# Kernel head, low-rank gate, last value projection and final normalisation: loads deferred, the gate matmul moved to split float32r, two value strips merged, and the closing norm shortened

A Trainium2 kernel in Tile, reviewed for correctness before it was run.

## The reference

~~~python
import jax, jax.numpy as jnp
from jax import lax
import numpy as np
D_MODEL = 2048
BATCH = 1
SEQ = 256
DEPTH = 2
D_MIX = D_MODEL
GLA_HEADS = 4
GLA_DV = D_MIX // 2 // GLA_HEADS
GLA_DK = GLA_DV // 2
GLA_GATE_RANK = 16
GLA_TAU = 16.0
GLA_CHUNK = 64
RET_HEADS = 4
RET_DV = D_MIX // 2 // RET_HEADS
RET_DK = RET_DV
RET_CHUNK = 64
ROPE_BASE = 10000.0
D_FF = 4 * D_MODEL
EPS = 1e-6
MAX_POS_OFFSET = 1024
GLA_QK = GLA_HEADS * GLA_DK
GLA_V = GLA_HEADS * GLA_DV
RET_QK = RET_HEADS * RET_DK
RET_V = RET_HEADS * RET_DV
D_IN_PROJ = 2 * GLA_QK + 2 * GLA_V + GLA_GATE_RANK + 2 * RET_QK + 2 * RET_V
kernel_name = "hybrid_gla_retention_sqrelu"
def _split_points():
    widths = [GLA_QK, GLA_QK, GLA_V, GLA_V, GLA_GATE_RANK, RET_QK, RET_QK, RET_V, RET_V]
    pts, acc = [], 0
    for w in widths[:-1]:
        acc += w
        pts.append(acc)
    return pts
def rms_norm(x, g):
    xf = x.astype(jnp.float32)
    y = xf * lax.rsqrt(jnp.mean(xf * xf, axis=-1, keepdims=True) + EPS)
    return (y * g.astype(jnp.float32)).astype(x.dtype)
def head_rms_norm(o, n_heads, g):
    b, s, _ = o.shape
    of = o.astype(jnp.float32).reshape(b, s, n_heads, -1)
    y = of * lax.rsqrt(jnp.mean(of * of, axis=-1, keepdims=True) + EPS)
    return y.reshape(b, s, -1) * g.astype(jnp.float32)
def head_group_norm(o, n_heads, g, beta):
    b, s, _ = o.shape
    of = o.astype(jnp.float32).reshape(b, s, n_heads, -1)
    mu = jnp.mean(of, axis=-1, keepdims=True)
    c = of - mu
    y = c * lax.rsqrt(jnp.mean(c * c, axis=-1, keepdims=True) + EPS)
    return y.reshape(b, s, -1) * g.astype(jnp.float32) + beta.astype(jnp.float32)
def to_chunks(t, n_heads, chunk):
    b, s, _ = t.shape
    return t.reshape(b, s // chunk, chunk, n_heads, -1).transpose(0, 3, 1, 2, 4)
def from_chunks(t):
    b, h, n, c, d = t.shape
    return t.transpose(0, 2, 3, 1, 4).reshape(b, n * c, h * d)
def chunk_state_scan(decay, local):
    def step(s, inp):
        d, u = inp
        return d[..., None] * s + u, s
    s0 = jnp.zeros_like(local[:, :, 0])
    _, states = lax.scan(step, s0, (jnp.moveaxis(decay, 2, 0), jnp.moveaxis(local, 2, 0)))
    return jnp.moveaxis(states, 0, 2)
def gla_mixer(q, k, v, log_a):
    c = GLA_CHUNK
    q = to_chunks(q, GLA_HEADS, c) * (GLA_DK ** -0.5)
    k = to_chunks(k, GLA_HEADS, c)
    v = to_chunks(v, GLA_HEADS, c)
    g = to_chunks(log_a.astype(jnp.float32), GLA_HEADS, c)
    b = jnp.cumsum(g, axis=3)
    b_last = b[:, :, :, -1:, :]
    q_dec = q * jnp.exp(b)
    k_dec = k * jnp.exp(-b)
    k_tail = k * jnp.exp(b_last - b)
    causal = jnp.tril(jnp.ones((c, c), dtype=bool))
    scores = jnp.where(causal, jnp.einsum('bhnik,bhnjk->bhnij', q_dec, k_dec), 0.0)
    o_intra = jnp.einsum('bhnij,bhnjv->bhniv', scores, v)
    local = jnp.einsum('bhnjk,bhnjv->bhnkv', k_tail, v)
    states = chunk_state_scan(jnp.exp(b_last[:, :, :, 0, :]), local)
    o_inter = jnp.einsum('bhnik,bhnkv->bhniv', q_dec, states)
    return from_chunks(o_intra + o_inter)
def apply_rotary(t, cos, sin):
    half = t.shape[-1] // 2
    t1, t2 = t[..., :half], t[..., half:]
    return jnp.concatenate([t1 * cos - t2 * sin, t2 * cos + t1 * sin], axis=-1)
def retention_mixer(q, k, v, cos, sin):
    c = RET_CHUNK
    bsz, s, _ = q.shape
    q = apply_rotary(q.reshape(bsz, s, RET_HEADS, RET_DK), cos, sin).reshape(bsz, s, -1)
    k = apply_rotary(k.reshape(bsz, s, RET_HEADS, RET_DK), cos, sin).reshape(bsz, s, -1)
    q = to_chunks(q, RET_HEADS, c)
    k = to_chunks(k, RET_HEADS, c) * (RET_DK ** -0.5)
    v = to_chunks(v, RET_HEADS, c)
    n_chunks = q.shape[2]
    heads = jnp.arange(RET_HEADS, dtype=jnp.float32)
    log_gamma = jnp.log1p(-(2.0 ** (-5.0 - heads)))
    idx = jnp.arange(c, dtype=jnp.float32)
    rel = idx[:, None] - idx[None, :]
    decay_mask = jnp.where(rel >= 0.0,
                           jnp.exp(log_gamma[:, None, None] * jnp.maximum(rel, 0.0)), 0.0)
    scores = jnp.einsum('bhnid,bhnjd->bhnij', q, k) * decay_mask[None, :, None]
    o_intra = jnp.einsum('bhnij,bhnjv->bhniv', scores, v)
    inner = jnp.exp(log_gamma[:, None] * (idx[None, :] + 1.0))
    tail = jnp.exp(log_gamma[:, None] * (c - 1.0 - idx[None, :]))
    local = jnp.einsum('bhnjd,bhnjv->bhndv', k * tail[None, :, None, :, None], v)
    chunk_decay = jnp.broadcast_to(jnp.exp(log_gamma * c)[None, :, None, None],
                                   (bsz, RET_HEADS, n_chunks, RET_DK))
    states = chunk_state_scan(chunk_decay, local)
    o_inter = jnp.einsum('bhnid,bhndv->bhniv', q, states) * inner[None, :, None, :, None]
    return from_chunks(o_intra + o_inter)
def setup_inputs(seed: int = 0) -> dict:
    key = jax.random.key(seed)
    ks = jax.random.split(key, 16)
    f32 = jnp.float32
    x = jax.random.normal(ks[0], (BATCH, SEQ, D_MODEL), f32)
    offsets = jax.random.randint(ks[1], (BATCH, 1), 0, MAX_POS_OFFSET, dtype=jnp.int32)
    positions = offsets + jnp.arange(SEQ, dtype=jnp.int32)[None, :]
    def gain(k, n):
        return 1.0 + 0.02 * jax.random.normal(k, (DEPTH, n), f32)
    return {
        "x": x,
        "positions": positions,
        "attn_norm": gain(ks[2], D_MODEL),
        "w_in": jax.random.normal(ks[3], (DEPTH, D_MODEL, D_IN_PROJ), f32) * D_MODEL ** -0.5,
        "gla_gate_up": jax.random.normal(ks[4], (DEPTH, GLA_GATE_RANK, GLA_QK), f32) * GLA_GATE_RANK ** -0.5,
        "gla_gate_bias": 0.1 * jax.random.normal(ks[5], (DEPTH, GLA_QK), f32),
        "gla_out_norm": gain(ks[6], GLA_V),
        "ret_norm_gain": gain(ks[7], RET_V),
        "ret_norm_bias": 0.02 * jax.random.normal(ks[8], (DEPTH, RET_V), f32),
        "w_out": jax.random.normal(ks[9], (DEPTH, D_MIX, D_MODEL), f32) * D_MIX ** -0.5,
        "mlp_norm": gain(ks[10], D_MODEL),
        "w_up": jax.random.normal(ks[11], (DEPTH, D_MODEL, D_FF), f32) * D_MODEL ** -0.5,
        "w_down": jax.random.normal(ks[12], (DEPTH, D_FF, D_MODEL), f32) * D_FF ** -0.5,
        "final_norm": 1.0 + 0.02 * jax.random.normal(ks[13], (D_MODEL,), f32),
    }
def reference(x, positions, attn_norm, w_in, gla_gate_up, gla_gate_bias, gla_out_norm,
              ret_norm_gain, ret_norm_bias, w_out, mlp_norm, w_up, w_down, final_norm):
    inv_freq = ROPE_BASE ** (-jnp.arange(0, RET_DK, 2, dtype=jnp.float32) / RET_DK)
    ang = positions.astype(jnp.float32)[..., None] * inv_freq
    cos = jnp.cos(ang)[:, :, None, :]
    sin = jnp.sin(ang)[:, :, None, :]
    split_pts = _split_points()
    for l in range(DEPTH):
        h = rms_norm(x, attn_norm[l])
        proj = h @ w_in[l]
        gq, gk, gv, gg, gr, rq, rk, rv, rg = jnp.split(proj, split_pts, axis=-1)
        log_a = jax.nn.log_sigmoid((gr @ gla_gate_up[l] + gla_gate_bias[l]).astype(jnp.float32)) / GLA_TAU
        o_gla = gla_mixer(gq, gk, gv, log_a)
        o_gla = head_rms_norm(o_gla, GLA_HEADS, gla_out_norm[l]) * jax.nn.silu(gg.astype(jnp.float32))
        o_ret = retention_mixer(rq, rk, rv, cos, sin)
        o_ret = head_group_norm(o_ret, RET_HEADS, ret_norm_gain[l], ret_norm_bias[l]) * jax.nn.silu(rg.astype(jnp.float32))
        mix = jnp.concatenate([o_gla, o_ret], axis=-1).astype(x.dtype)
        x = x + mix @ w_out[l]
        h = rms_norm(x, mlp_norm[l])
        x = x + jnp.square(jax.nn.relu(h @ w_up[l])) @ w_down[l]
    return rms_norm(x, final_norm)
_drawn_inputs = setup_inputs
def setup_inputs(seed=0):
    import zlib
    import numpy as np
    out = dict(_drawn_inputs(seed))
    spreads = {}
    factors = {'gla_out_norm': 16.832,
     'ret_norm_gain': 17.141,
     'ret_norm_bias': 17.105,
     'final_norm': 21.565,
     'mlp_norm': 4.134}
    for name, (base, spread) in spreads.items():
        noise = np.random.default_rng([zlib.crc32(name.encode()), seed]).standard_normal(out[name].shape)
        drawn = base * np.exp(spread * noise) if base else spread * noise
        out[name] = __import__('jax').numpy.asarray(drawn.astype(out[name].dtype))
    for name, factor in factors.items():
        out[name] = (out[name] * factor).astype(out[name].dtype)
    return out
~~~

## The kernel before

This version passed the check below.

~~~python
from contextlib import ExitStack
from functools import partial
import numpy as np
import concourse.bass as bass
import concourse.tile as tile
from concourse import mybir
from concourse._compat import with_exitstack
F32 = mybir.dt.float32
F32R = mybir.dt.float32r
I32 = mybir.dt.int32
AF = mybir.ActivationFunctionType
ALU = mybir.AluOpType
PSUM = bass.MemoryType.PSUM
P = 128
D = 2048
S = 256
DEPTH = 2
KT = D // P
NT = S // P
H = 4
DV = 256
GDK = 128
RANK = 16
CH = 64
DFF = 4 * D
FB = 16
NFB = DFF // P // FB
EPS = 1e-6
VS = DV + RANK
WW = 2 * DV
WP = 1024
GLA_Q, GLA_K, GLA_V, GLA_G = 0, 512, 1024, 2048
GLA_R = 3072
RET_Q, RET_K, RET_V, RET_G = 3088, 4112, 5136, 6160
def w_in_plan():
    def v(g, h):
        return ("v", g, h, (GLA_V if g == "g" else RET_V) + h * DV, DV)
    def gate(g, h):
        return ("g", g, h, (GLA_G if g == "g" else RET_G) + h * DV, DV)
    def wide(*parts):
        return [("w", parts, None, None, None)]
    def gla(h):
        return [("t", "g", "k0", h, GLA_K + h * GDK), ("t", "g", "q0", h, GLA_Q + h * GDK)]
    def ret(h):
        return [("t", "r", f"{n}{i}", h, o + h * DV + i * P) for n, o in (("k", RET_K), ("q", RET_Q))
                for i in range(2)]
    plan = []
    for h in range(H):
        if h:
            plan += ret(h) + wide(v("r", h), gate("r", h))
        else:
            plan += ret(h) + wide(v("r", h), ("a", "g", None, GLA_R, RANK)) + wide(gate("r", h))
    for h in range(H - 2):
        plan += gla(h) + wide(v("g", h), gate("g", h))
    a, b = H - 2, H - 1
    return plan + gla(a) + gla(b) + (wide(gate("g", a), gate("g", b)) + wide(v("g", a))
                                       + wide(v("g", b)))
def wide_plan():
    return [(parts, sum(p[4] for p in parts)) for what, parts, *_ in w_in_plan() if what == "w"]
NFIRST = 4
SC, OU = 3, 6
AHEAD = 2
NC = 4
SW = D // NC
X_AT = {0: (0, 1), 1: (2,), 2: (3, 4), 4: (5, 6, 7)}
MIX_ORDER = list(range(8, 16)) + list(range(8))
C_DM, C_TRI, C_ID, C_MSK, C_ONE, C_N = 0, 1024, 1152, 1280, 1536, 1537
N_ATT, N_MLP, N_GLA, N_INV, N_N = 0, 32, 64, 80, 81
TWO_PI = 2.0 * np.pi
PI1 = 6.28125
PI2 = float(np.float32(np.round((TWO_PI - PI1) * 2**21) / 2**21))
PI3 = float(np.float32(TWO_PI - PI1 - PI2))
PI_F = float(np.nextafter(np.float32(np.pi), np.float32(0)))
MAGIC = 12582912.0
def wides_before(i, n):
    return sum(c == n for _, c in wide_plan()[:i])
def constants():
    c = np.zeros((P, C_N), np.float32)
    p = np.arange(P)[:, None]
    i = np.arange(S)[None, :]
    for h in range(H):
        lg = np.float64(np.log1p(-(np.float32(2.0) ** np.float32(-5 - h)), dtype=np.float32))
        m = np.where(i >= p, np.exp(lg * np.maximum(i - p, 0)), 0.0) / 16.0
        c[:, C_DM + h * S:C_DM + (h + 1) * S] = m
    j = np.arange(P)[None, :]
    c[:, C_TRI:C_TRI + P] = np.where((p <= j) & (p // CH == j // CH), 1.0 / 16.0, 0.0)
    c[:, C_ID:C_ID + P] = np.eye(P)
    c[:, C_ONE] = 1.0
    c[:, C_MSK:C_MSK + S] = i >= p
    return c
@with_exitstack
def hybrid_kernel(ctx: ExitStack, tc: tile.TileContext, xT, positions, w_first, w_in_t, w_in_w, w_in_v0, w_in_n,
                  w_out, w_up, w_down, gate_up, norms, rows, gain, x_tok, consts, out):
    nc = tc.nc
    pool = lambda name, bufs, **kw: ctx.enter_context(tc.tile_pool(name=name, bufs=bufs, **kw))
    cp = pool("const", 1)
    rawp = pool("raw", 3)
    hip = pool("hi", 4)
    lop = pool("lo", 4)
    zp = pool("z", 32)
    tp = pool("tmp", 10)
    hp = pool("head", 11)
    mp = pool("mix", 2)
    sp = pool("small", 4)
    accp = pool("acc", 4, space=PSUM)
    mxp = pool("mx", 4, space=PSUM)
    V, A, G, T = nc.vector, nc.scalar, nc.gpsimd, nc.tensor
    xt = cp.tile([P, NT, D], F32, name="xt")
    cst = cp.tile([P, C_N], F32, name="cst")
    nrm = cp.tile([P, N_N], F32, name="nrm")
    nc.scalar.dma_start(out=nrm, in_=norms)
    A.preload_act_table_set("trig_and_small")
    pos = tp.tile([P, S], F32, tag="t", name="pos").bitcast(I32)
    wup = cp.tile([RANK + 1, DEPTH, H * GDK], F32, name="wup")
    dm = lambda h: cst[:, C_DM + h * S:C_DM + (h + 1) * S]
    tri = cst[:, C_TRI:C_TRI + P]
    ident = cst[:, C_ID:C_ID + P]
    ones = cst[:, C_ONE:C_ONE + 1]
    msk = cst[:, C_MSK:C_MSK + S].bitcast(I32)
    def tmp(name):
        return tp.tile([P, S], F32, tag="t", name=name)
    def head(name, n=S):
        return hp.tile([P, S], F32, tag="h", name=name)[:, :n]
    def tt(out, a, b, op, e=None):
        return (e or V).tensor_tensor(out=out, in0=a, in1=b, op=op)
    def stt(out, a, s, b, op0, op1):
        return V.scalar_tensor_tensor(out=out, in0=a, scalar=s, in1=b, op0=op0, op1=op1)
    trig = cp.tile([P, 2, S], F32, name="trig")
    sin, cos = trig[:, 0, :], trig[:, 1, :]
    def rotary_angles():
        rnd = tmp("rnd")
        V.tensor_copy(out=sin, in_=pos)
        V.tensor_scalar(out=sin, in0=sin, scalar1=nrm[:, N_INV:N_INV + 1], scalar2=None, op0=ALU.mult)
        V.tensor_scalar(out=rnd, in0=sin, scalar1=1.0 / TWO_PI, scalar2=MAGIC, op0=ALU.mult, op1=ALU.add)
        V.tensor_scalar(out=rnd, in0=rnd, scalar1=MAGIC, scalar2=None, op0=ALU.subtract)
        for c in (PI1, PI2, PI3):
            stt(sin, rnd, -c, sin, ALU.mult, ALU.add)
        V.tensor_scalar(out=sin, in0=sin, scalar1=PI_F, scalar2=-PI_F, op0=ALU.min, op1=ALU.max)
        stt(cos, sin, -1.0, sin, ALU.mult, ALU.max)
        V.tensor_scalar(out=cos, in0=cos, scalar1=-1.0, scalar2=float(np.pi / 2), op0=ALU.mult, op1=ALU.add)
    def rotary_tables():
        A.activation(out=trig, in_=trig, func=AF.Sin)
        tc.keep_in_program_order(A.preload_act_table_set("natural_log_exp_and_others"))
    def w_pieces():
        yield w_first[0], 2
        yield w_first[1], 1
        for i in range(2, KT // 2, 2):
            yield w_first[i:i + 2].rearrange("i p c -> p i c"), 2
        ti, vi = 0, 0
        for l in range(DEPTH):
            for n, (what, *_) in enumerate(w_in_plan()):
                if what == "w":
                    n = wide_plan()[vi][1]
                    src = w_in_v0[l] if n == VS else (w_in_w if n == WW else w_in_n)[l, wides_before(vi, n)]
                    for u in range(src.shape[0]):
                        yield src[u], 2
                    vi = (vi + 1) % len(wide_plan())
                elif l or n >= NFIRST:
                    yield w_in_t[ti], 2
                    ti += 1
            for c in range(NC):
                for u in range(4):
                    yield w_out[l, c, u], 2
            for b in range(NFB):
                for f in range(FB):
                    yield w_up[l, b * FB + f], 2
                for c in range(NC):
                    for u in range(4):
                        yield w_down[l, b, c, u], 2
    def split(raw):
        n = raw.shape[1]
        hi = hip.tile([P, WP], F32R, tag="hi", name="hi")
        lo = lop.tile([P, WP], F32R, tag="lo", name="lo")
        A.copy(out=hi[:, :n], in_=raw)
        tt(lo[:, :n], raw, hi[:, :n].bitcast(F32), ALU.subtract)
        return hi, lo
    def split_pieces():
        for src, parts in w_pieces():
            raw = rawp.tile([P, 2 * WP], F32, tag="raw", name="raw")
            n = int(np.prod(src.shape[1:]))
            dst = raw[:, :n]
            if len(src.shape) == 3:
                dst = dst.rearrange("p (i c) -> p i c", i=src.shape[1])
            nc.sync.dma_start(out=dst, in_=src)
            for u in range(parts):
                yield split(raw[:, u * (n // parts):(u + 1) * (n // parts)])
    stream, ahead = split_pieces(), []
    def take(n=AHEAD, peek=False):
        while len(ahead) <= n:
            ahead.append(next(stream, None))
        return None if peek else ahead.pop(0)
    def mm3(acc, hi, lo, js, zs, k):
        ws = [slice(j * P, (j + 1) * P) for j in js]
        for i in range(2):
            T.matmul(acc, hi[:, ws[i]], zs[i], start=(k + i == 0), stop=False)
        for i in range(2):
            T.matmul(acc[:, :S], lo[:, ws[i]], zs[i][:, :S], start=False, stop=(k + i == KT - 1))
    def new_acc():
        return accp.tile([P, 512], F32, tag="acc", name="acc")
    def mat(zs):
        acc = new_acc()
        for u in range(2):
            hi, lo = take()
            for kk in range(0, 8, 2):
                mm3(acc, hi, lo, (kk, kk + 1), zs[8 * u + kk:8 * u + kk + 2], 8 * u + kk)
        return acc
    def mat_pair(zs, between):
        accs = [new_acc(), new_acc()]
        def mm(m, w, ks):
            for k in ks[::2]:
                mm3(accs[m], *w, (k % 8, k % 8 + 1), zs[k:k + 2], k)
        mm(0, take(), range(8))
        w = take()
        between()
        mm(0, w, range(8, 12))
        mm(1, take(), range(8))
        mm(0, w, range(12, 16))
        mm(1, take(), range(8, 16))
        return accs
    def strip(zs, order, done, kept=1, every=2):
        ps = [new_acc() for t in range(NT)]
        left = []
        def mm(u, t, hi, lo):
            for kk in range(2):
                z, ks = zs[order[2 * u + kk]], slice(kk * SW, (kk + 1) * SW)
                zh, zl = z[:, t * P:(t + 1) * P], z[:, S + t * P:S + (t + 1) * P]
                T.matmul(ps[t], zh, hi[:, ks], start=(u + kk == 0), stop=False)
                T.matmul(ps[t], zh, lo[:, ks], start=False, stop=False)
                T.matmul(ps[t], zl, hi[:, ks], start=False, stop=(2 * u + kk == KT - 1))
        for u in range(KT // 2):
            w = take(AHEAD if u < KT // 2 - kept else min(AHEAD, kept - 1))
            if u < KT // 2 - kept:
                for t in range(NT):
                    mm(u, t, *w)
                if u % every == every - 1:
                    step()
            else:
                left.append((u, *w))
        for t in range(NT):
            for u, hi, lo in left:
                mm(u, t, hi, lo)
            done(t, ps[t])
    def mats(zs, before, done):
        accs = [new_acc() for _ in range(NFIRST)]
        for i in range(KT // 2):
            before(i)
            if i == 0:
                for kk in range(2):
                    hi, lo = take(0)
                    for m in range(NFIRST):
                        T.matmul(accs[m], hi[:, m * P:(m + 1) * P], zs[kk], start=(kk == 0), stop=False)
                    for m in range(NFIRST):
                        T.matmul(accs[m][:, :S], lo[:, m * P:(m + 1) * P], zs[kk][:, :S], start=False, stop=False)
                continue
            hi, lo = take(min(i, AHEAD))
            for m in range(NFIRST):
                mm3(accs[m], hi, lo, (m, NFIRST + m), zs[2 * i:2 * i + 2], 2 * i)
                if i == KT // 2 - 1:
                    done(m, accs[m])
    def total(acc):
        r = tmp("right")
        A.copy(out=r, in_=acc[:, S:])
        a = tmp("sum")
        tt(a, acc[:, :S], r, ALU.add)
        return a
    def ztile():
        return zp.tile([P, 2 * S], F32R, tag="z", name="z")
    def to_z(src, gain=None):
        z = ztile()
        if gain is None:
            A.copy(out=z[:, :S], in_=src)
            tt(z[:, S:], src, z[:, :S].bitcast(F32), ALU.subtract)
        else:
            A.activation(out=z[:, :S], in_=src, func=AF.Copy, scale=gain)
            stt(z[:, S:], src, gain, z[:, :S].bitcast(F32), ALU.mult, ALU.subtract)
        return z
    def rsqrt(v, n, y, e=G):
        t = sp.tile([P, 4], F32, tag="rs_t", name="rs_t")
        V.tensor_scalar(out=t[:, :n].bitcast(I32), in0=v.bitcast(I32), scalar1=1, scalar2=None,
                        op0=ALU.logical_shift_right)
        V.tensor_scalar(out=y[:, :n].bitcast(I32), in0=t[:, :n].bitcast(I32), scalar1=-1.0,
                        scalar2=float(0x5F3759DF), op0=ALU.mult, op1=ALU.add)
        for _ in range(3):
            tt(t[:, :n], y[:, :n], y[:, :n], ALU.mult, e)
            if e is V:
                stt(t[:, :n], t[:, :n], -0.5, v, ALU.mult, ALU.mult)
                stt(y[:, :n], t[:, :n], 1.5, y[:, :n], ALU.add, ALU.mult)
            else:
                tt(t[:, :n], t[:, :n], v, ALU.mult, e)
                e.tensor_scalar(out=t[:, :n], in0=t[:, :n], scalar1=-0.5, scalar2=1.5, op0=ALU.mult, op1=ALU.add)
                tt(y[:, :n], y[:, :n], t[:, :n], ALU.mult, e)
    class Norm:
        def __init__(self, col):
            self.col, self.z, self.R = col, [None] * KT, None
            self.sq = sp.tile([P, NT, NC], F32, tag="sq", name="sq", bufs=2)
            self.r = cp.tile([P, NT], F32, tag="r_tok", name="r_tok", bufs=2)
        def spread(self):
            ps = mxp.tile([P, 512], F32, tag="mx", name="ps_R")
            for t in range(NT):
                T.matmul(ps[:, t * P:(t + 1) * P], self.r[:, t:t + 1].broadcast_to([P, P]), ident,
                         start=True, stop=True)
            R = cp.tile([P, S], F32, tag="R", name="R", bufs=2)
            A.copy(out=R, in_=ps[:, :S])
            self.R = R
        def square(self, c, t, ps):
            A.activation(out=ps, in_=xt[:, t, c * SW:(c + 1) * SW], func=AF.Square,
                         accum_out=self.sq[:, t, c:c + 1])
        def transpose(self, c):
            for k in range(c * SW // P, (c + 1) * SW // P, 2):
                pt = mxp.tile([P, 2, S], F32, tag="mx", name="ps_x")
                for i in range(2):
                    for t in range(NT):
                        T.transpose(pt[:, i, t * P:(t + 1) * P], xt[:, t, (k + i) * P:(k + i + 1) * P], ident)
                for i in range(2):
                    f = self.col + k + i
                    self.z[k + i] = to_z(pt[:, i, :], nrm[:, f:f + 1])
        def scale(self, e=G, ts=slice(0, NT)):
            n = ts.stop - ts.start
            v = sp.tile([P, NT], F32, tag="rv", name="rv")
            V.tensor_reduce(out=v[:, :n], in_=self.sq[:, ts, :], axis=mybir.AxisListType.X, op=ALU.add)
            V.tensor_scalar(out=v[:, :n], in0=v[:, :n], scalar1=1.0 / D, scalar2=EPS, op0=ALU.mult, op1=ALU.add)
            rsqrt(v[:, :n], n, self.r[:, ts], e)
    pending, now = [], [0]
    def after(n, fn, *args):
        pending.append((now[0] + n, fn, args))
    def step():
        now[0] += 1
        for p in [p for p in pending if p[0] <= now[0]]:
            pending.remove(p)
            p[1](*p[2])
    s_sb = [cp.tile([P, S + P], F32, name=f"s_{i}") for i in range(2)]
    for a in s_sb:
        G.memset(a, 0.0)
    def parts(s):
        hi = mp.tile([P, S + P], F32R, tag="s_hi", name="s_hi", bufs=2)
        lo = mp.tile([P, S + P], F32R, tag="s_lo", name="s_lo", bufs=2)
        A.copy(out=hi, in_=s)
        tt(lo, s, hi.bitcast(F32), ALU.subtract)
        return hi, lo
    def load_x(a, b):
        nc.sync.dma_start(out=x[:, a:b, :], in_=xT[:, a:b, :])
    norm = Norm(N_ATT)
    first, xs = [], {}
    def load_x(j):
        xs[j] = ztile().bitcast(F32)
        nc.sync.dma_start(out=xs[j].rearrange("p (k s) -> p k s", k=2), in_=xT[:, 2 * j:2 * j + 2, :])
    def begin(i):
        for j in X_AT.get(i, ()):
            load_x(j)
            if i + j == 0:
                take(0, True)
        if i == 2:
            nc.sync.dma_start(out=pos, in_=positions.broadcast_to([P, S]))
        if i == 7:
            nc.sync.dma_start(out=cst, in_=consts)
            nc.sync.dma_start(out=wup, in_=gate_up)
            nc.sync.dma_start(out=xt, in_=x_tok)
        for k in (2 * i, 2 * i + 1):
            f = norm.col + k
            norm.z[k] = to_z(xs[i][:, k % 2 * S:(k % 2 + 1) * S], nrm[:, f:f + 1])
    def squares(cs):
        for c in cs:
            for t in range(NT):
                norm.square(c, t, ztile().bitcast(F32))
    def finish(norm, t):
        norm.scale(V, slice(t, t + 1))
        for i, (a, b) in enumerate(((0, 512), (512, 1024), (1024, 1536), (1536, 2048))):
            xc = xt[:, t, a:b]
            if i % 2:
                A.activation(out=xc, in_=xc, func=AF.Copy, scale=norm.r[:, t:t + 1])
            else:
                V.tensor_scalar(out=xc, in0=xc, scalar1=norm.r[:, t:t + 1], scalar2=None, op0=ALU.mult)
            nc.sync.dma_start(out=out[:, t, a:b], in_=xc)
    mats(norm.z, begin, lambda m, acc: first.append(total(acc)))
    for l in range(DEPTH):
        z_att = norm.z
        mix = [None] * KT
        st = {}
        now[0] = 0
        row = cp.tile([P, 2, H, DV], F32, tag="row", name="row")
        nc.sync.dma_start(out=row.rearrange("p a h c -> p (a h c)"), in_=rows[l:l + 1].broadcast_to([P, 2 * H * DV]))
        cosR = mp.tile([P, S], F32, tag="cosR", name="cosR", bufs=1)
        sinR = mp.tile([P, S], F32, tag="sinR", name="sinR", bufs=1)
        late = []
        def with_R(fn, *args):
            if norm.R is None:
                late.append((fn, args))
            else:
                fn(*args)
        def spread():
            norm.spread()
            tt(cosR, cos, norm.R, ALU.mult)
            tt(sinR, sin, norm.R, ALU.mult)
            for fn, args in late:
                fn(*args)
        def wide(parts, last):
            n = sum(p[4] for p in parts)
            if last:
                ps = [mxp.tile([P, 512], F32, tag="mx", name=f"ps_v{t}") for t in range(NT)]
            else:
                ps = [new_acc() for t in range(NT)]
            kp = 4 if n == DV else 2
            for u in range(KT // kp):
                hi, lo = take()
                for kk in range(kp):
                    k = u * kp + kk
                    ks = slice(kk * n, (kk + 1) * n)
                    for t in range(NT):
                        zh = z_att[k][:, t * P:(t + 1) * P]
                        zl = z_att[k][:, S + t * P:S + (t + 1) * P]
                        T.matmul(ps[t][:, :n], zh, hi[:, ks], start=(k == 0), stop=False)
                        T.matmul(ps[t][:, :n], zh, lo[:, ks], start=False, stop=False)
                        T.matmul(ps[t][:, :n], zl, hi[:, ks], start=False, stop=(k == KT - 1))
                if u % 2 and u < KT // kp - 1:
                    step()
            c = 0
            for kind, g, h, _, w in parts:
                {"v": values, "a": low_rank, "g": silu_gate}[kind](g, h, [a[:, c:c + w] for a in ps])
                c += w
        def low_rank(g, h, ps):
            gr = sp.tile([P, NT, RANK], F32, tag="gr", name="gr", bufs=1)
            for t in range(NT):
                A.activation(out=gr[:, t, :], in_=ps[t], func=AF.Copy, scale=norm.r[:, t:t + 1])
            after(2, gates_t, gr)
        def values(g, h, ps):
            vh = mp.tile([P, NT, DV], F32R, tag="vh", name="vh", bufs=2)
            vl = mp.tile([P, NT, DV], F32R, tag="vl", name="vl", bufs=2)
            for t in range(NT):
                rt = norm.r[:, t:t + 1]
                A.activation(out=vh[:, t, :], in_=ps[t], func=AF.Copy, scale=rt)
                stt(vl[:, t, :], ps[t], rt, vh[:, t, :].bitcast(F32), ALU.mult, ALU.subtract)
            after(2, st[g, h].update, {"v": (vh, vl)})
        def gates_t(gr):
            grT = head("grT")[:RANK + 1, :]
            V.memset(grT, 1.0)
            pt = mxp.tile([P, 512], F32, tag="mx", name="ps_gr")
            for t in range(NT):
                T.transpose(pt[:RANK, t * P:(t + 1) * P], gr[:, t, :], ident)
            V.tensor_copy(out=grT[:RANK, :], in_=pt[:RANK, :S])
            after(2, gates, grT)
        def gates(grT):
            la = []
            for t in range(NT):
                pz = mxp.tile([P, 512], F32, tag="mx", name="ps_z")
                T.matmul(pz, grT[:, t * P:(t + 1) * P], wup[:, l, :], start=True, stop=True)
                a = mp.tile([P, 512], F32, tag="la", name="la", bufs=2)
                for i in range(2):
                    cs = slice(i * S, (i + 1) * S)
                    e = tmp("ge")
                    A.activation(out=e, in_=pz[:, cs], func=AF.Abs)
                    A.activation(out=e, in_=e, func=AF.Exp, scale=-1.0)
                    A.activation(out=e, in_=e, func=AF.Ln, bias=1.0)
                    stt(a[:, cs], pz[:, cs], 0.0, e, ALU.min, ALU.subtract)
                la.append(a)
            st["la"] = la
        def silu_gate(g, h, ps):
            sg = mp.tile([P, NT, DV], F32, tag="sg", name="sg", bufs=2)
            for t in range(NT):
                rt = norm.r[:, t:t + 1]
                gt = tmp("g")
                A.activation(out=gt, in_=ps[t], func=AF.Copy, scale=rt)
                e = tmp("ge")
                A.activation(out=e, in_=gt, func=AF.Exp, scale=-1.0)
                after(1 + t, silu_half, g, h, sg, t, gt, e)
        def silu_half(g, h, sg, t, gt, e):
            V.tensor_scalar(out=e, in0=e, scalar1=1.0, scalar2=None, op0=ALU.add)
            V.reciprocal(out=e, in_=e)
            tt(sg[:, t, :], gt, e, ALU.mult)
            if t == NT - 1:
                st.setdefault((g, h), {})["sg"] = sg
        def gla_decay(h):
            pb = mxp.tile([P, 512], F32, tag="mx", name="ps_b")
            for t in range(NT):
                T.matmul(pb[:, t * P:(t + 1) * P], st["la"][t][:, h * GDK:(h + 1) * GDK], tri, start=True, stop=True)
            bl = sp.tile([P, 4], F32, tag="bl", name="bl")
            V.tensor_copy(out=bl, in_=pb[:, CH - 1:S:CH])
            eb = head("eb")
            enb = head("enb")
            et = head("et", 3 * CH)
            A.activation(out=eb, in_=pb[:, :S], func=AF.Exp)
            A.activation(out=enb, in_=pb[:, :S], func=AF.Exp, scale=-1.0)
            for c in range(3):
                A.activation(out=et[:, c * CH:(c + 1) * CH], in_=pb[:, c * CH:(c + 1) * CH], func=AF.Exp,
                             scale=-1.0, bias=bl[:, c:c + 1])
            st["g", h].update(eb=eb, enb=enb, et=et)
        def gla_k(h, a):
            d = st["g", h]
            kr = tmp("kr")
            tt(kr, a, norm.R, ALU.mult)
            d["kd"] = head("kd")
            d["kt"] = kt = head("kt", 3 * CH)
            d["kx"] = kx = head("kx", 2 * CH)
            tt(d["kd"], kr, d["enb"], ALU.mult)
            tt(kt, kr[:, :3 * CH], d["et"], ALU.mult)
            V.tensor_scalar(out=kx[:, :CH], in0=kt[:, :CH], scalar1=d["eb"][:, 2 * CH - 1:2 * CH], scalar2=None,
                            op0=ALU.mult)
            V.tensor_copy(out=kx[:, CH:], in_=kt[:, CH:2 * CH])
        def gla_q(h, a):
            d = st["g", h]
            eb = d["eb"]
            qr = tmp("qr")
            tt(qr, a, norm.R, ALU.mult)
            qd = head("qd")
            stt(qd, qr, GDK ** -0.5, eb, ALU.mult, ALU.mult)
            qx = head("qx", 2 * CH)
            V.tensor_copy(out=qx[:, :CH], in_=qd[:, 2 * CH:3 * CH])
            V.tensor_scalar(out=qx[:, CH:], in0=qd[:, 3 * CH:], scalar1=eb[:, 3 * CH - 1:3 * CH], scalar2=None,
                            op0=ALU.mult)
            d.update(qd=qd, qx=qx)
        def gla_scores(h):
            d = st["g", h]
            kd, kt, kx, qd, qx = d["kd"], d["kt"], d["kx"], d["qd"], d["qx"]
            ps = mxp.tile([P, 512], F32, tag="mx", name="ps_s")
            def mm(rows, cols, k, q):
                T.matmul(ps[rows, cols], k, q, start=True, stop=True)
            every, up, c = slice(0, P), slice(0, CH), lambda a, b: slice(a * CH, b * CH)
            mm(every, c(0, 2), kd[:, :P], qd[:, :P])
            mm(up, c(1, 2), kt[:, c(0, 1)], qd[:, c(1, 2)])
            mm(every, c(2, 4), kx, qx)
            mm(every, c(4, 6), kd[:, P:], qd[:, P:])
            mm(up, c(5, 6), kt[:, c(2, 3)], qd[:, c(3, 4)])
            s = s_sb[h % 2]
            V.copy_predicated(out=s[:, :S], mask=msk, data=ps[:, :S])
            V.copy_predicated(out=s[:, S:], mask=msk[:, :P], data=ps[:, S:S + P])
            d["s"] = parts(s)
        def rotate(d, part, a, b):
            u, w = tmp("u"), tmp("w")
            o = [head("rot0"), head("rot1")]
            tt(o[0], a, cosR, ALU.mult)
            tt(u, b, sinR, ALU.mult)
            tt(o[0], o[0], u, ALU.subtract)
            tt(o[1], b, cosR, ALU.mult)
            tt(w, a, sinR, ALU.mult)
            tt(o[1], o[1], w, ALU.add)
            d[part] = o
        def ret_scores(h):
            d = st["r", h]
            k, q = d["k"], d["q"]
            ps = mxp.tile([P, 512], F32, tag="mx", name="ps_s")
            for i in range(2):
                T.matmul(ps[:, :S], k[i][:, :P], q[i], start=(i == 0), stop=(i == 1))
            for i in range(2):
                T.matmul(ps[:, S:S + P], k[i][:, P:], q[i][:, P:], start=(i == 0), stop=(i == 1))
            s = s_sb[h % 2]
            tt(s[:, :S], ps[:, :S], dm(h), ALU.mult)
            tt(s[:, S:], ps[:, S:S + P], dm(h)[:, :P], ALU.mult)
            d["s"] = parts(s)
        def head_out(g, h):
            d = st[g, h]
            if "v" not in d:
                after(1, head_out, g, h)
                return
            (sh, sl), (vh, vl) = d["s"], d["v"]
            po = mxp.tile([P, NT, DV], F32, tag="mx", name="ps_o")
            blocks = [(0, 0, 0), (1, 0, P), (1, 1, S)]
            for n, (t, j, c) in enumerate(blocks):
                cs = slice(c, c + P)
                T.matmul(po[:, t, :], sh[:, cs], vh[:, j, :], start=(j == 0), stop=False)
                T.matmul(po[:, t, :], sh[:, cs], vl[:, j, :], start=False, stop=False)
                T.matmul(po[:, t, :], sl[:, cs], vh[:, j, :], start=False, stop=(j == t))
            mv = sp.tile([P, NT, 2], F32, tag="mv", name="mv")
            for t in range(NT):
                bs = sp.tile([P, 6], F32, tag="bs", name="bs")
                V.bn_stats(out=bs, in_=po[:, t, :])
                V.bn_aggr(out=mv[:, t, :], in_=bs)
            ms = sp.tile([P, NT], F32, tag="ms", name="ms")
            if g == "g":
                tt(ms, mv[:, :, 0], mv[:, :, 0], ALU.mult)
                stt(ms, ms, EPS, mv[:, :, 1], ALU.add, ALU.add)
            else:
                V.tensor_scalar(out=ms, in0=mv[:, :, 1], scalar1=EPS, scalar2=None, op0=ALU.add)
            y = sp.tile([P, NT], F32, tag="rs_y", name="rs_y")
            rsqrt(ms, NT, y)
            after(2, head_norm, g, h, po, mv, y)
            after(4, head_mix, g, h)
        def head_norm(g, h, po, mv, y):
            on = [head("on0"), head("on1")]
            for t in range(NT):
                if g == "g":
                    V.tensor_scalar(out=on[t], in0=po[:, t, :], scalar1=y[:, t:t + 1], scalar2=None, op0=ALU.mult)
                else:
                    V.tensor_scalar(out=on[t], in0=po[:, t, :], scalar1=mv[:, t, 0:1],
                                    scalar2=y[:, t:t + 1], op0=ALU.subtract, op1=ALU.mult)
            st[g, h]["on"] = on
            after(1, head_gate, g, h)
        def head_gate(g, h):
            d = st[g, h]
            if "sg" not in d:
                after(1, head_gate, g, h)
                return
            for t in range(NT):
                o = d["on"][t]
                if g == "r":
                    tt(o, o, row[:, 0, h, :], ALU.mult)
                    tt(o, o, row[:, 1, h, :], ALU.add)
                tt(o, o, d["sg"][:, t, :], ALU.mult)
            d["gated"] = True
        def head_mix(g, h):
            d = st[g, h]
            if "gated" not in d:
                after(1, head_mix, g, h)
                return
            pt = mxp.tile([P, 2, S], F32, tag="mx", name="ps_t")
            for i in range(2):
                for t in range(NT):
                    T.transpose(pt[:, i, t * P:(t + 1) * P], d["on"][t][:, i * P:(i + 1) * P], ident)
            for i in range(2):
                if g == "g":
                    f = N_GLA + l * 8 + 2 * h + i
                    z = to_z(pt[:, i, :], nrm[:, f:f + 1])
                else:
                    z = to_z(pt[:, i, :])
                mix[(0 if g == "g" else 8) + 2 * h + i] = z
        def begin_norm():
            norm.transpose(NC - 1)
            norm.scale()
        plan = w_in_plan()
        if l:
            first = [total(a) for a in mat_pair(z_att, begin_norm)]
        for n, (what, g, part, h, _) in enumerate(plan):
            if what == "w":
                wide(g, n == len(plan) - 1)
            else:
                d = st.setdefault((g, h), {})
                a = first[n] if n < len(first) else total(mat(z_att))
                if part == "k0" and g == "g":
                    gla_decay(h)
                if g == "g":
                    if part == "k0":
                        gla_k(h, a)
                    else:
                        gla_q(h, a)
                        after(SC, gla_scores, h)
                        after(OU, head_out, g, h)
                else:
                    d.setdefault("ab", []).append(a)
                    if part[1] == "1":
                        with_R(rotate, d, part[0], *d.pop("ab"))
                    if part == "q1":
                        first_head = l == 0 and h == 0
                        after(SC + 3 * first_head, ret_scores, h)
                        after(OU + 2 * first_head, head_out, g, h)
            if n == len(first) - 1:
                if l == 0:
                    after(1, rotary_angles)
                    after(1, squares, range(2))
                    after(2, squares, range(2, 4))
                    after(2, norm.scale)
                    after(3, rotary_tables)
                after(4 if l == 0 else 1, spread)
            step()
        def add(norm, c, t, ps, fin=None):
            xc = xt[:, t, c * SW:(c + 1) * SW]
            tt(xc, xc, ps, ALU.add)
            if norm is not None:
                norm.square(c, t, ps)
                if fin is not None:
                    tt(xc, xc, fin[:, c * SW:(c + 1) * SW], ALU.mult)
                elif t == NT - 1 and c < NC - 1:
                    after(2, norm.transpose, c)
        norm = Norm(N_MLP + l * KT)
        for c in range(NC):
            strip(mix, MIX_ORDER, partial(add, norm, c), every=1 if c == 0 else 2)
            step()
        nxt, fin = None, None
        late = []
        def up(a, us, f):
            if norm.R is None:
                late.append((a, us, f))
                return
            while late:
                up(*late.pop(0))
            g = tmp("ug")
            tt(g, a, norm.R, ALU.mult)
            u = tmp("uu")
            stt(u, g, 0.0, g, ALU.max, ALU.mult)
            us[f] = to_z(u)
        for b in range(NFB):
            us = [None] * FB
            if b == 0:
                two = mat_pair(norm.z, begin_norm)
                after(1, norm.spread)
            for f in range(FB):
                a = total(two[f] if b == 0 and f < 2 else mat(norm.z))
                step()
                up(a, us, f)
            if b == NFB - 1:
                nxt = Norm(N_ATT + (l + 1) * KT if l + 1 < DEPTH else None)
                if l + 1 == DEPTH:
                    fin = cp.tile([P, D], F32, tag="row", name="fin")
                    nc.sync.dma_start(out=fin, in_=gain.broadcast_to([P, D]))
            for c in range(NC):
                last = fin is not None and c == NC - 1
                def done(t, ps):
                    add(nxt, c, t, ps, fin)
                    if last:
                        finish(nxt, t)
                strip(us, range(KT), done, 4 if last else 1)
                step()
        norm = nxt
def tiles_of(w):
    *lead, kp, mj = w.shape
    a = w.reshape(*lead, kp // P, P, mj // P, P)
    n = len(lead)
    a = a.transpose(*range(n), n + 2, n + 1, n, n + 3)
    return np.ascontiguousarray(a).reshape(*lead, mj // P, P, (kp // P) * P)
def strips_of(w, parts):
    *lead, kp, n = w.shape
    a = w.reshape(*lead, parts, KT // parts, P, n)
    m = len(lead)
    a = a.transpose(*range(m), m, m + 2, m + 1, m + 3)
    return np.ascontiguousarray(a).reshape(*lead, parts, P, KT // parts * n)
def first_of(w, n):
    *lead, kp, mj = w.shape
    a = np.moveaxis(w.reshape(*lead, KT // n, n, P, mj), -2, -3)
    return np.ascontiguousarray(a).reshape(*lead, KT // n, P, n * mj)
def columns(a):
    return np.ascontiguousarray(a.reshape(-1, P).T)
def kernel(**inputs):
    import concourse.bacc as _bacc
    from concourse.bass_utils import run_bass_kernel_spmd as _run
    a = {k: np.asarray(v) for k, v in inputs.items()}
    w_in = a["w_in"]
    plan = w_in_plan()
    t_cols = np.concatenate([w_in[:, :, c:c + P] for what, _, _, _, c in plan if what == "t"], axis=2)
    wides = [np.concatenate([w_in[:, :, p[3]:p[3] + p[4]] for p in parts], axis=2) for parts, _ in wide_plan()]
    chunks = lambda w: np.stack(np.split(w, NC, axis=-1), axis=-3)
    w_out = a["w_out"].reshape(DEPTH, KT, P, D)[:, MIX_ORDER].reshape(DEPTH, D, D)
    w_down = a["w_down"].reshape(DEPTH, NFB, FB * P, D)
    x = a["x"][0]
    arrays = {
        "xT": np.ascontiguousarray(x.reshape(S, KT, P).transpose(2, 1, 0)),
        "positions": np.ascontiguousarray(a["positions"]),
        "w_first": first_of(t_cols[0, :, :NFIRST * P], 2),
        "w_in_t": tiles_of(t_cols).reshape(-1, P, D)[NFIRST:],
        "w_in_w": strips_of(np.stack([w for w in wides if w.shape[2] == WW], axis=1), 4),
        "w_in_v0": strips_of(wides[0], 4),
        "w_in_n": strips_of(np.stack([w for w in wides if w.shape[2] == DV], axis=1), 2),
        "w_out": strips_of(chunks(w_out), 4),
        "w_up": tiles_of(a["w_up"]),
        "w_down": strips_of(chunks(w_down), 4),
        "gate_up": np.ascontiguousarray(
            np.concatenate([a["gla_gate_up"], a["gla_gate_bias"][:, None, :]], axis=1).transpose(1, 0, 2)),
        "norms": np.ascontiguousarray(np.concatenate(
            [columns(a[n]) for n in ("attn_norm", "mlp_norm", "gla_out_norm")]
            + [(10000.0 ** (-np.arange(0, DV, 2) / DV)).astype(np.float32)[:, None]], axis=1)),
        "rows": np.ascontiguousarray(np.concatenate([a["ret_norm_gain"], a["ret_norm_bias"]], axis=1)),
        "gain": a["final_norm"][None],
        "x_tok": np.ascontiguousarray(x.reshape(NT, P, D).transpose(1, 0, 2)),
        "consts": constants(),
    }
    nc = _bacc.Bacc("TRN2", target_bir_lowering=False, num_devices=1)
    args = [nc.dram_tensor(n, v.shape, mybir.dt.from_np(v.dtype), kind="ExternalInput").ap()
            for n, v in arrays.items()]
    args.append(nc.dram_tensor("y", (P, NT, D), F32, kind="ExternalOutput").ap())
    with tile.TileContext(nc) as tc:
        hybrid_kernel(tc, *args)
    r = _run(nc, [arrays], core_ids=[0])
    y = r.results[0]["y"]
    return np.ascontiguousarray(y.transpose(1, 0, 2)).reshape(1, S, D)
~~~

## The change

The change takes work off the start and end of the kernel. Constants, gate weights, token-major x and the norm rows load later through the `after` schedule, and a few dummy matmuls keep the tensor engine busy from the start. The low-rank gate becomes one float32r matmul over three stacked 32-row groups (hi·hi, hi·lo, lo·hi) in place of a plain fp32 one, and the last two GLA value projections share one 512-wide strip. In the final norm most of the sum of squares is prepared early, and a short Newton chain carries its constant factor in a pre-scaled `fin`.

~~~diff
--- before.py
+++ after.py
@@ -52,17 +52,18 @@
             plan += ret(h) + wide(v("r", h), ("a", "g", None, GLA_R, RANK)) + wide(gate("r", h))
     for h in range(H - 2):
         plan += gla(h) + wide(v("g", h), gate("g", h))
     a, b = H - 2, H - 1
-    return plan + gla(a) + gla(b) + (wide(gate("g", a), gate("g", b)) + wide(v("g", a))
-                                       + wide(v("g", b)))
+    return plan + gla(a) + gla(b) + wide(gate("g", a), gate("g", b)) + wide(v("g", a), v("g", b))
 def wide_plan():
     return [(parts, sum(p[4] for p in parts)) for what, parts, *_ in w_in_plan() if what == "w"]
 NFIRST = 4
 SC, OU = 3, 6
 AHEAD = 2
 NC = 4
+ROWS = 32
 SW = D // NC
+NWARM = 5
 X_AT = {0: (0, 1), 1: (2,), 2: (3, 4), 4: (5, 6, 7)}
 MIX_ORDER = list(range(8, 16)) + list(range(8))
 C_DM, C_TRI, C_ID, C_MSK, C_ONE, C_N = 0, 1024, 1152, 1280, 1536, 1537
 N_ATT, N_MLP, N_GLA, N_INV, N_N = 0, 32, 64, 80, 81
@@ -110,9 +111,9 @@
     nrm = cp.tile([P, N_N], F32, name="nrm")
     nc.scalar.dma_start(out=nrm, in_=norms)
     A.preload_act_table_set("trig_and_small")
     pos = tp.tile([P, S], F32, tag="t", name="pos").bitcast(I32)
-    wup = cp.tile([RANK + 1, DEPTH, H * GDK], F32, name="wup")
+    wup = cp.tile([3 * ROWS, DEPTH, H * GDK], F32R, name="wup")
     dm = lambda h: cst[:, C_DM + h * S:C_DM + (h + 1) * S]
     tri = cst[:, C_TRI:C_TRI + P]
     ident = cst[:, C_ID:C_ID + P]
     ones = cst[:, C_ONE:C_ONE + 1]
@@ -338,9 +339,9 @@
         tt(lo, s, hi.bitcast(F32), ALU.subtract)
         return hi, lo
     def load_x(a, b):
         nc.sync.dma_start(out=x[:, a:b, :], in_=xT[:, a:b, :])
-    norm = Norm(N_ATT)
+    norm, st = Norm(N_ATT), {}
     first, xs = [], {}
     def load_x(j):
         xs[j] = ztile().bitcast(F32)
         nc.sync.dma_start(out=xs[j].rearrange("p (k s) -> p k s", k=2), in_=xT[:, 2 * j:2 * j + 2, :])
@@ -350,36 +351,63 @@
             if i + j == 0:
                 take(0, True)
         if i == 2:
             nc.sync.dma_start(out=pos, in_=positions.broadcast_to([P, S]))
-        if i == 7:
-            nc.sync.dma_start(out=cst, in_=consts)
-            nc.sync.dma_start(out=wup, in_=gate_up)
-            nc.sync.dma_start(out=xt, in_=x_tok)
         for k in (2 * i, 2 * i + 1):
             f = norm.col + k
             norm.z[k] = to_z(xs[i][:, k % 2 * S:(k % 2 + 1) * S], nrm[:, f:f + 1])
+    def stack_weights(wraw):
+        A.copy(out=wup, in_=wraw)
+        rs = slice(ROWS, 2 * ROWS)
+        tt(wup[rs], wraw[rs], wup[rs].bitcast(F32), ALU.subtract)
+    def load_constants():
+        nc.sync.dma_start(out=cst, in_=consts)
+        wraw = cp.tile([3 * ROWS, DEPTH, H * GDK], F32, tag="row", name="wraw")
+        for j in range(3):
+            nc.sync.dma_start(out=wraw[j * ROWS:(j + 1) * ROWS], in_=gate_up)
+        after(1, stack_weights, wraw)
+    def load_row(l):
+        row = cp.tile([P, 2, H, DV], F32, tag="row", name="row")
+        nc.sync.dma_start(out=row.rearrange("p a h c -> p (a h c)"), in_=rows[l:l + 1].broadcast_to([P, 2 * H * DV]))
+        st["row"] = row
     def squares(cs):
         for c in cs:
             for t in range(NT):
                 norm.square(c, t, ztile().bitcast(F32))
-    def finish(norm, t):
-        norm.scale(V, slice(t, t + 1))
-        for i, (a, b) in enumerate(((0, 512), (512, 1024), (1024, 1536), (1536, 2048))):
-            xc = xt[:, t, a:b]
-            if i % 2:
-                A.activation(out=xc, in_=xc, func=AF.Copy, scale=norm.r[:, t:t + 1])
+    def sum_so_far(norm, t, c):
+        V.tensor_reduce(out=c, in_=norm.sq[:, t, :NC - 1], axis=mybir.AxisListType.X, op=ALU.add)
+        V.tensor_scalar(out=c, in0=c, scalar1=1.0 / D, scalar2=EPS, op0=ALU.mult, op1=ALU.add)
+    def finish(norm, t, c):
+        v, y, h = (sp.tile([P, 1], F32, tag=n, name=n, bufs=2) for n in ("fv", "fy", "fh"))
+        V.tensor_scalar(out=v, in0=norm.sq[:, t, NC - 1:], scalar1=1.0 / D, scalar2=c, op0=ALU.mult, op1=ALU.add)
+        V.tensor_scalar(out=h.bitcast(I32), in0=v.bitcast(I32), scalar1=1, scalar2=None,
+                        op0=ALU.logical_shift_right)
+        V.tensor_scalar(out=y.bitcast(I32), in0=h.bitcast(I32), scalar1=-1.0,
+                        scalar2=float(0x5F3759DF - 2 ** 31), op0=ALU.mult, op1=ALU.add)
+        for three in (3.0, 12.0, 768.0):
+            V.tensor_scalar(out=h, in0=v, scalar1=y, scalar2=y, op0=ALU.mult, op1=ALU.mult)
+            stt(y, h, three, y, ALU.subtract, ALU.mult)
+        for i in (1, 0, 2, NC - 1):
+            xc, queue = xt[:, t, i * SW:(i + 1) * SW], nc.sync
+            if i == 0:
+                V.tensor_scalar(out=xc, in0=xc, scalar1=y, scalar2=None, op0=ALU.mult)
+            elif i == NC - 1:
+                stt(xc, xc, y, fin[:, i * SW:], ALU.mult, ALU.mult)
             else:
-                V.tensor_scalar(out=xc, in0=xc, scalar1=norm.r[:, t:t + 1], scalar2=None, op0=ALU.mult)
-            nc.sync.dma_start(out=out[:, t, a:b], in_=xc)
+                A.activation(out=xc, in_=xc, func=AF.Copy, scale=y)
+                queue = nc.scalar
+            queue.dma_start(out=out[:, t, i * SW:(i + 1) * SW], in_=xc)
+    fin = None
+    warm = mxp.tile([P, 512], F32, tag="mx", name="warm")
+    for _ in range(NWARM):
+        T.matmul(warm[:, :S], s_sb[0][:, :P], s_sb[0][:, :S], start=True, stop=True)
     mats(norm.z, begin, lambda m, acc: first.append(total(acc)))
     for l in range(DEPTH):
         z_att = norm.z
         mix = [None] * KT
         st = {}
         now[0] = 0
-        row = cp.tile([P, 2, H, DV], F32, tag="row", name="row")
-        nc.sync.dma_start(out=row.rearrange("p a h c -> p (a h c)"), in_=rows[l:l + 1].broadcast_to([P, 2 * H * DV]))
+        after(8, load_row, l)
         cosR = mp.tile([P, S], F32, tag="cosR", name="cosR", bufs=1)
         sinR = mp.tile([P, S], F32, tag="sinR", name="sinR", bufs=1)
         late = []
         def with_R(fn, *args):
@@ -417,27 +445,34 @@
             for kind, g, h, _, w in parts:
                 {"v": values, "a": low_rank, "g": silu_gate}[kind](g, h, [a[:, c:c + w] for a in ps])
                 c += w
         def low_rank(g, h, ps):
-            gr = sp.tile([P, NT, RANK], F32, tag="gr", name="gr", bufs=1)
-            for t in range(NT):
-                A.activation(out=gr[:, t, :], in_=ps[t], func=AF.Copy, scale=norm.r[:, t:t + 1])
-            after(2, gates_t, gr)
+            g3 = head("g3", NT * 3 * ROWS).rearrange("p (t c) -> p t c", t=NT)
+            V.memset(g3, 0.0)
+            for j in range(2):
+                V.memset(g3[:, :, j * ROWS + RANK:j * ROWS + RANK + 1], 1.0)
+            hl = sp.tile([P, NT, RANK], F32R, tag="gr", name="gr", bufs=1)
+            for t in range(NT):
+                rt = norm.r[:, t:t + 1]
+                A.activation(out=hl[:, t, :], in_=ps[t], func=AF.Copy, scale=rt)
+                stt(g3[:, t, 2 * ROWS:2 * ROWS + RANK], ps[t], rt, hl[:, t, :].bitcast(F32), ALU.mult, ALU.subtract)
+                for j in range(2):
+                    V.tensor_copy(out=g3[:, t, j * ROWS:j * ROWS + RANK], in_=hl[:, t, :].bitcast(F32))
+            after(2, gates_t, g3)
         def values(g, h, ps):
             vh = mp.tile([P, NT, DV], F32R, tag="vh", name="vh", bufs=2)
             vl = mp.tile([P, NT, DV], F32R, tag="vl", name="vl", bufs=2)
             for t in range(NT):
                 rt = norm.r[:, t:t + 1]
                 A.activation(out=vh[:, t, :], in_=ps[t], func=AF.Copy, scale=rt)
                 stt(vl[:, t, :], ps[t], rt, vh[:, t, :].bitcast(F32), ALU.mult, ALU.subtract)
             after(2, st[g, h].update, {"v": (vh, vl)})
-        def gates_t(gr):
-            grT = head("grT")[:RANK + 1, :]
-            V.memset(grT, 1.0)
+        def gates_t(g3):
             pt = mxp.tile([P, 512], F32, tag="mx", name="ps_gr")
             for t in range(NT):
-                T.transpose(pt[:RANK, t * P:(t + 1) * P], gr[:, t, :], ident)
-            V.tensor_copy(out=grT[:RANK, :], in_=pt[:RANK, :S])
+                T.transpose(pt[:3 * ROWS, t * P:(t + 1) * P], g3[:, t, :], ident)
+            grT = head("grT").bitcast(F32R)[:3 * ROWS, :]
+            V.tensor_copy(out=grT, in_=pt[:3 * ROWS, :S])
             after(2, gates, grT)
         def gates(grT):
             la = []
             for t in range(NT):
@@ -590,10 +625,10 @@
                 return
             for t in range(NT):
                 o = d["on"][t]
                 if g == "r":
-                    tt(o, o, row[:, 0, h, :], ALU.mult)
-                    tt(o, o, row[:, 1, h, :], ALU.add)
+                    tt(o, o, st["row"][:, 0, h, :], ALU.mult)
+                    tt(o, o, st["row"][:, 1, h, :], ALU.add)
                 tt(o, o, d["sg"][:, t, :], ALU.mult)
             d["gated"] = True
         def head_mix(g, h):
             d = st[g, h]
@@ -637,34 +672,35 @@
                     if part[1] == "1":
                         with_R(rotate, d, part[0], *d.pop("ab"))
                     if part == "q1":
                         first_head = l == 0 and h == 0
-                        after(SC + 3 * first_head, ret_scores, h)
-                        after(OU + 2 * first_head, head_out, g, h)
+                        after(SC + 4 * first_head, ret_scores, h)
+                        after(OU + 3 * first_head, head_out, g, h)
             if n == len(first) - 1:
                 if l == 0:
+                    after(1, partial(nc.sync.dma_start, out=xt, in_=x_tok))
                     after(1, rotary_angles)
-                    after(1, squares, range(2))
-                    after(2, squares, range(2, 4))
-                    after(2, norm.scale)
-                    after(3, rotary_tables)
-                after(4 if l == 0 else 1, spread)
+                    after(2, load_constants)
+                    after(2, rotary_tables)
+                    for i, cs in enumerate(((0,), (1, 2), (3,))):
+                        after(2 + i, squares, cs)
+                    after(4, norm.scale)
+                after(5 if l == 0 else 1, spread)
             step()
         def add(norm, c, t, ps, fin=None):
             xc = xt[:, t, c * SW:(c + 1) * SW]
             tt(xc, xc, ps, ALU.add)
             if norm is not None:
                 norm.square(c, t, ps)
-                if fin is not None:
+                if fin is not None and c < NC - 1:
                     tt(xc, xc, fin[:, c * SW:(c + 1) * SW], ALU.mult)
-                elif t == NT - 1 and c < NC - 1:
+                elif fin is None and t == NT - 1 and c < NC - 1:
                     after(2, norm.transpose, c)
         norm = Norm(N_MLP + l * KT)
         for c in range(NC):
             strip(mix, MIX_ORDER, partial(add, norm, c), every=1 if c == 0 else 2)
             step()
-        nxt, fin = None, None
-        late = []
+        nxt, late = None, []
         def up(a, us, f):
             if norm.R is None:
                 late.append((a, us, f))
                 return
@@ -688,14 +724,18 @@
                 nxt = Norm(N_ATT + (l + 1) * KT if l + 1 < DEPTH else None)
                 if l + 1 == DEPTH:
                     fin = cp.tile([P, D], F32, tag="row", name="fin")
                     nc.sync.dma_start(out=fin, in_=gain.broadcast_to([P, D]))
+                    after(1, partial(V.tensor_scalar, out=fin, in0=fin, scalar1=2.0 ** -13, scalar2=None, op0=ALU.mult))
+                    sums = [sp.tile([P, 1], F32, name=f"sum{t}", bufs=1) for t in range(NT)]
             for c in range(NC):
                 last = fin is not None and c == NC - 1
                 def done(t, ps):
                     add(nxt, c, t, ps, fin)
                     if last:
-                        finish(nxt, t)
+                        finish(nxt, t, sums[t])
+                    elif fin is not None and c == NC - 2:
+                        after(2, sum_so_far, nxt, t, sums[t])
                 strip(us, range(KT), done, 4 if last else 1)
                 step()
         norm = nxt
 def tiles_of(w):
@@ -739,9 +779,10 @@
         "w_out": strips_of(chunks(w_out), 4),
         "w_up": tiles_of(a["w_up"]),
         "w_down": strips_of(chunks(w_down), 4),
         "gate_up": np.ascontiguousarray(
-            np.concatenate([a["gla_gate_up"], a["gla_gate_bias"][:, None, :]], axis=1).transpose(1, 0, 2)),
+            np.concatenate([a["gla_gate_up"], a["gla_gate_bias"][:, None, :],
+                            np.zeros((DEPTH, ROWS - RANK - 1, H * GDK), np.float32)], axis=1).transpose(1, 0, 2)),
         "norms": np.ascontiguousarray(np.concatenate(
             [columns(a[n]) for n in ("attn_norm", "mlp_norm", "gla_out_norm")]
             + [(10000.0 ** (-np.arange(0, DV, 2) / DV)).astype(np.float32)[:, None]], axis=1)),
         "rows": np.ascontiguousarray(np.concatenate([a["ret_norm_gain"], a["ret_norm_bias"]], axis=1)),
~~~

## The check

The check is the build for the chip, then a run in the instruction-level simulator with its race detector on. The run must end, and the outputs must be finite and agree with the reference within bounds. The ways it can end:

A. it passes
B. a data race: two accesses to the same memory (SBUF, PSUM or DRAM) that nothing orders, a PSUM bank conflict among them
C. a semaphore race: a wait that different increments can meet, or an increment or clear that is not ordered with a wait and can change what the wait sees
D. deadlock or hang: instructions wait on each other for ever, whether the build finds the cycle, the simulator stops, or the run times out
E. NaN or inf turns up in an output or on the way
F. wrong values: finite, but they differ from the reference by more than the check allows
G. a read of memory that was never written or still holds another tile's data, or an access out of bounds
H. the build refuses the kernel: no space, an operand or instruction that the hardware rules do not allow, or a check of the builder such as low-precision accumulation
I. the chip stops the program with an error

## The review, before the run

**Schedule, layer 0.** After n=3, `now` is 4. The VS strip has 8 units and steps at u=1, 3, 5, giving 5, 6, 7.
- The `xt` DMA is due at 4, `load_constants` at 5 and `stack_weights` at 6.
- `squares` run at 5, 6, 7. `norm.scale` is also due at 7 but was appended after the last `squares`, so it runs second.
- `values` and `low_rank` read `norm.r` after the step to 7. This is on the edge but correct.
- `spread` (first reader of `ident`) runs at 8, `gates_t` at 9, `ret_scores` (reads `dm`) at 10, and `gates` (reads `wup`) at 11. All come after their loads.
- `load_row` is due at 8 and the first `head_gate` comes at 15. In layer 1 that gate comes at 13. `st["row"]` therefore always exists.

**Tag "row", one slot.** `wraw` (written at 5, last read at 6), `row` (from 8) and `fin` (last MLP block) follow each other in program order. No slot cycle arises.

**Merged value strip.** There are now seven WW strips and one DV strip. `wides_before` and the host stacks both derive from the same plan. Eight takes of two 512-wide k-tiles match four pieces in two parts.
- Let N be `now` at q0 of head 2. `values` runs at N+10 and the updates fall at N+12, ahead of the retried `head_out` in the list.
- Norms run at N+14, gates at N+15 and mixes at N+16, which is u=4 of the first w_out strip. `mix[4]` is first needed at u=6.
- PSUM "mx" holds at most `ps_v0`, `ps_v1` and two `ps_o`, which is four slots. The `ps_t` tiles come after `values` has read `ps_v`. `vh`/`vl` and `s_hi`/`s_lo` need two slots each and have two.

**Gate matmul.** `g3` is zeroed over all 192 columns, with ones at columns 16 and 48 only. The groups are hi, hi, lo against W-hi, W-lo, W-hi. The bias enters as hi plus lo, and the padding rows are zero on both sides.
- All 96 rows of `wraw`, `wup` and `grT` are written before being read.
- The quadrant-1 subtract has both SBUF inputs at partition 32. The Trainium skill's page "VectorE: DVE Perf Modes" names inputs in different quadrants as the hang case, and this is not it.
- Each float32r operand has a float32r producer.

**Final norm.** The seed `0x5F3759DF - 2 ** 31` gives about -1.08e9 for v near 1. That fits int32 and is the usual seed with its sign bit set.
- From -r0 the steps with 3, 12, 768 give +2r1, -16r2, +8192r3. The 2^-13 in `fin` cancels this exactly.
- `fin` is scaled at the first step of strip c=0, before its first use. Columns c<3 are multiplied in `add`, and c=3 only in `finish`, so each is multiplied once.
- `sum_so_far` is due two steps after c=2 and runs at u=1 of c=3. `finish` comes after u=3. EPS is added once.

**Warm-up.** `s_sb[0]` is zeroed by GpSimd first. The `warm` bank is never read, and its slot frees.

**SBUF space.** With 32-byte padding, the old pools come to about 212480 bytes per partition. The new `fv`/`fy`/`fh` (two each) and two `sum` tiles add 256, giving 212736. The Trainium skill's page "SBUF — State Buffer" leaves about 208 KiB, which is 212992. This fits narrowly.

**Least trusted.** `finish` deserves the least trust. It passes whole [P, 1] tiles as scalars (`scalar1=y`, `scale=y`, `scalar2=c`), where older code always passed slices, and it mixes an immediate with a pointer scalar. Bare tiles are already accepted as tensor operands, so this probably builds. Together with the small SBUF margin, it makes a build refusal the main alternative.

Chances: A 81%, B 2%, C 1%, D 3%, E 1%, F 3%, G 2%, H 6%, I 1%.
Forecast: A

## The result

The version passed the check. It also gave the right result on a Trainium2 chip.

## Which parts matter

Each of these was run through the same check:

- the change without its part at lines 114 to 357 (from `wup = cp.tile([RANK + 1, DEPTH, H * GDK], F32, name="wup")`) of the kernel before: was refused by the build ("AssertionError: in_.size() = 32768, out.size() = 17408 in_.shape = (32, 2, 512), out.shape = (17, 2, 512) /   line 802, in kernel: hybrid_kernel(tc, *args) /   line 407, in hybrid_kernel: mats(norm.z, begin, lambda m, acc: first.append(total(acc)))")
- the change without its part at lines 421 to 595 (from `gr = sp.tile([P, NT, RANK], F32, tag="gr", name="gr", bufs=1)`) of the kernel before: was refused by the build ("AssertionError: matmul contraction dimension (K) mismatch: lhsT has 17, rhs has 96 /   line 791, in kernel: hybrid_kernel(tc, *args) /   line 681, in hybrid_kernel: step()")

## Why

**Deferred loads.** The version passed, so the new order of writes and reads held. Tile orders a read after a write only if the write comes earlier in the traced code, and the `after` counts arrange that.
- At n=3 of layer 0 `now` is 3. The `xt` DMA is therefore due at 4, `load_constants` at 5, `squares` at 5, 6 and 7, `after(4, norm.scale)` at 7, and `spread` at 8.
- `spread` is the first reader of `ident`, three steps after `cst` is loaded.
- `norm.scale` has no slack. The last step inside the first wide strip is 7, and `values` and `low_rank` read `norm.r` straight after it. With `after(5, norm.scale)` both would read an unwritten tile (not run).

**The shared "row" slot.** `wraw`, `row` and `fin` share one slot, and each tile's last reader precedes the next tile's first write in code order. `stack_weights` reads `wraw` at 6 and `load_row` writes `row` at 8. The first `head_gate` that reads `st["row"]` comes at 15 in layer 0 and 13 in layer 1.

**Gate matmul.** Host padding, `wup`, `g3` and `grT` must agree on 32-row groups. Two runs with a part left out show this.
- With the old `wup` and loads but the padded `gate_up`, the build stopped on `in_.size() = 32768, out.size() = 17408`. That is 32 rows against 17, with 2 × 512 elements per row.
- With the old gate code but the new `wup`, it stopped on `lhsT has 17, rhs has 96`.

The value is right because the groups of `g3` are hi, hi, lo and the groups of `wup` are hi, lo, hi. `V.memset(g3, 0.0)` covers every padding column. The ones are set only for `range(2)`. A third one, at column 80, would add the high part of the bias twice (not run).

**Merged value strip.** With N the count at `q0` of head 2, `values` runs at N+10 and the updates at N+12. The updates stand before the retried `head_out` in `pending`, so both heads proceed at N+12, and `head_mix` follows at N+16. That is the step after u=4 of the first w_out strip, and `mix[4]` is first used at u=6. A delay of two more steps would hand `strip` a `None` (not run).

**Final norm.**
- The seed `float(0x5F3759DF - 2 ** 31)` is the usual bit pattern with the sign bit set, so the chain starts at -r0.
- The constants 3, 12 and 768 then give 2·r1, -16·r2 and 8192·r3. The factor 2^-13 applied to `fin` cancels 8192 exactly.
- `fin` is scaled at u=1 of the first strip of the last block, before its first use.
- `if fin is not None and c < NC - 1` keeps the gain off the last column block, which `finish` multiplies itself. Without its `c < NC - 1` this block would get the gain twice (not run).
- `sum_so_far` runs at u=1 of the last strip, before `finish` in code order, and adds EPS once.

**Build questions.** The pass also settles that the kernel fits in SBUF and that bare [P, 1] tiles are accepted as `scalar1`, `scalar2` and `scale`.

**Not settled.** Both partial runs stopped on shapes during the build. They say nothing of the schedule, the Newton constants, the merged strip or the warm-up matmuls, none of which was run separately. Numerical margins are not shown.

## On a chip

A run on a Trainium2 chip also gave the right result, so values on hardware are confirmed for that run. No timing is shown, so whether the `NWARM` matmuls help is open; the Trainium skill's "TensorE: Matmul & The Clock Gate" ties the faster clock to about 3.4 µs of sustained activity.

## The review in hindsight

The forecast was right. What decided it was counting the `after` steps against the first readers, down to the place it called "on the edge but correct" (`norm.scale` at 7, then `norm.r` read). The Newton scale factors, worked through to 8192, decided the final norm.

It gave least trust to bare [P, 1] tiles as scalars in `finish` and to the narrow SBUF margin. The build accepted both. Keeping a build refusal as the main alternative was reasonable, because no line of the older code used those forms as scalars.

One count is missing. `g3` and `grT` now both come from the "h" tag, and the review did not check its 11 slots. In layer 0 the count is safe: four rotated tiles from step 8 until `ret_scores` at 10, plus `g3` from 7 to 9 and `grT` from 9 to 11, so six at most in that stretch.

## What to carry to other kernels

When loads are moved behind a step counter, write down the step of each load and of its first reader, and look for pairs with no slack. When a tile's row grouping changes, change the host array, the on-chip tile and both matmul operands together; here each partial version was refused on a shape. Where a shortened iteration carries a constant factor, follow the factor through every round and check that each output block meets the cancelling factor exactly once.
